# A change to a kernel

A Trainium2 kernel in raw Bass. Each change is traced through the code before it is run; then its result is given, and at the end why.

## The inputs

From the reference program:

~~~python
D_MODEL = 2048
BATCH = 1
SEQ = 1024
DEPTH = 1
DEC_BATCH = 8
DEC_SEQ = 16
PAST_LEN = 1024
CHUNK = 64
WINDOW = 128
WIN_CHUNKS = WINDOW // CHUNK
ATT_WIDTH = D_MODEL // 2
GLA_WIDTH = D_MODEL - ATT_WIDTH
HEAD_DIM = 64
N_HEADS = ATT_WIDTH // HEAD_DIM
N_KV = 4
GQA_REP = N_HEADS // N_KV
N_GLA = 4
GLA_DV = GLA_WIDTH // N_GLA
GLA_DK = GLA_DV // 2
GLA_KW = N_GLA * GLA_DK
GATE_RANK = 16
GATE_TAU = 16.0
EPS = 1e-6
ATT_SCALE = HEAD_DIM ** -0.5
ATT_CACHE = min(WINDOW, PAST_LEN)
IN_SIZES = (ATT_WIDTH, N_KV * HEAD_DIM, N_KV * HEAD_DIM, ATT_WIDTH,
            GLA_KW, GLA_KW, GLA_WIDTH, GLA_WIDTH, GATE_RANK)
IN_TOTAL = sum(IN_SIZES)
SPLITS = tuple(int(s) for s in np.cumsum(IN_SIZES)[:-1])
kernel_name = "hymba_swa_sink_gla_streaming_step"
_drawn_inputs = setup_inputs
def setup_inputs(seed: int = 0) -> dict:
    key = jax.random.key(seed)
    ks = jax.random.split(key, 16)
    f32 = jnp.float32
    nrm = jax.random.normal
    return {
        "x_prompt": nrm(ks[0], (BATCH, SEQ, D_MODEL), f32),
        "x_sample": nrm(ks[1], (DEC_BATCH, DEC_SEQ, D_MODEL), f32),
        "cache_k": nrm(ks[2], (DEPTH, DEC_BATCH, ATT_CACHE, N_KV, HEAD_DIM), f32),
        "cache_v": nrm(ks[3], (DEPTH, DEC_BATCH, ATT_CACHE, N_KV, HEAD_DIM), f32),
        "state_gla": nrm(ks[4], (DEPTH, DEC_BATCH, N_GLA, GLA_DK, GLA_DV), f32) * 0.5,
        "norm_g": 1.0 + 0.02 * nrm(ks[5], (DEPTH, D_MODEL), f32),
        "w_in": nrm(ks[6], (DEPTH, D_MODEL, IN_TOTAL), f32) * D_MODEL ** -0.5,
        "w_gate_up": nrm(ks[7], (DEPTH, GATE_RANK, GLA_KW), f32) * GATE_RANK ** -0.5,
        "b_gate": 0.1 * nrm(ks[8], (DEPTH, GLA_KW), f32),
        "q_norm_g": 1.0 + 0.02 * nrm(ks[9], (DEPTH, HEAD_DIM), f32),
        "k_norm_g": 1.0 + 0.02 * nrm(ks[10], (DEPTH, HEAD_DIM), f32),
        "sinks": 0.5 * nrm(ks[11], (DEPTH, N_HEADS), f32),
        "gla_norm_g": 1.0 + 0.02 * nrm(ks[12], (DEPTH, GLA_DV), f32),
        "w_out": nrm(ks[13], (DEPTH, ATT_WIDTH + GLA_WIDTH, D_MODEL), f32) * (ATT_WIDTH + GLA_WIDTH) ** -0.5,
    }
def setup_inputs(seed=0):
    import zlib
    import numpy as np
    out = dict(_drawn_inputs(seed))
    spreads = {}
    factors = {'q_norm_g': 64.0, 'sinks': 64.0, 'gla_norm_g': 23.926}
    for name, (base, spread) in spreads.items():
        noise = np.random.default_rng([zlib.crc32(name.encode()), seed]).standard_normal(out[name].shape)
        drawn = base * np.exp(spread * noise) if base else spread * noise
        out[name] = __import__('jax').numpy.asarray(drawn.astype(out[name].dtype))
    for name, factor in factors.items():
        out[name] = (out[name] * factor).astype(out[name].dtype)
    return out
~~~

## The kernel

This version passes the check below. Parts that the changes do not touch are left out, as marked.

~~~python
from contextlib import ExitStack
import concourse.bass as bass
from concourse import mybir
P = 128
D_MODEL = 2048
SEQ = 1024
DEC_BATCH = 8
DEC_SEQ = 16
CACHE = 128
HEAD_DIM = 64
N_HEADS = 16
N_KV = 4
GQA = N_HEADS // N_KV
N_GLA = 4
DK = 128
# ... lines 16 to 20 left out
TOK = SEQ + DEC_BATCH * DEC_SEQ
NT = TOK // P
NTP = SEQ // P
KT = D_MODEL // P
TN = 384
NG = TOK // TN
PAD = P
Q0, K0, V0, GA0, GQ0, GK0, GV0, GG0, LR0 = 0, 1024, 1280, 1536, 2560, 3072, 3584, 4608, 5632
IN_TOTAL = LR0 + RANK
# ... lines 30 to 36 stand in the diff
DEC_LEVELS = (8, 4, 2, 1)
F32 = mybir.dt.float32
F32R = mybir.dt.float32r
# ... lines 40 to 42 left out
AX = mybir.AxisListType
ds = bass.ds
# ... lines 45 to 52 left out
def project_in(nc, sem, dram):
    (x_p, x_s, cache_k, cache_v, state, norm_g, w_in, w_up, b_gate, qg, kg, sinks, gla_g, consts, tables,
     win_kp, win_vp, gla_p, win_ks, win_vs, gla_s, h_t, o_t) = dram
    with ExitStack() as ctx:
        def sb(name, shape, dt=F32):
            return ctx.enter_context(nc.sbuf_tensor(name, shape, dt))
# ... lines 59 to 61 left out
        w_hi = sb("w_hi", [P, KT, P], F32R)
        w_lo = sb("w_lo", [P, KT, P], F32R)
        xn = sb("xn", [P, D_MODEL])
        work = sb("work", [P, 9216])
        consts_sb = sb("consts_sb", [P, C_MASK0])
        tables_sb = sb("tables_sb", [P, M_ALL], U8)
        w_up_sb = sb("w_up_sb", [RANK + 1, N_GLA * DK])
        lr = sb("lr", [RANK + 1, P])
        sink_row = sb("sink_row", [P, N_HEADS])
        sink_dec = sb("sink_dec", [P, 2])
# ... lines 72 to 78 stand in the diff
        x_buf = [work[:, 0:D_MODEL], raw[:, :]]
        g_row = work[:, D_MODEL:2 * D_MODEL]
        ss, var, rstd = small[:, 0:2], small[:, 2:3], small[:, 3:4]
        stage = [xn[:, TN * n:TN * n + TN] for n in range(3)]
        tmp_a = xn[:, 3 * TN:4 * TN]
        tmp_b = xn[:, 4 * TN:5 * TN]
        banks = [ctx.enter_context(nc.psum_tensor(f"p1_{i}", [P, 512], F32)) for i in range(8)]
        acc = banks[0:3]
        xt_bank = banks[3:7]
        ss_bank = banks[7]
        ub = banks[3:8]
# ... lines 90 to 99 left out
        s_mh = sem("s_mh")
        s_whi = sem("s_whi")
# ... lines 102 to 105 left out
        s_store = [sem(f"s_store{i}") for i in range(3)]
# ... lines 107 to 111 left out
        s_sig = sem("s_sig")
        s_schain = sem("s_schain")
        s_zero = sem("s_zero")
        s_zst = sem("s_zst")
        s_tab = sem("s_tab")
# ... lines 117 to 124 left out
        sa_mk = sem("sa_mk")
        sa_neg = sem("sa_neg")
        sa_o = sem("sa_o")
        sa_out = sem("sa_out")
# ... lines 129 to 132 left out
        sa_st = sem("sa_st")
        sa_t = sem("sa_t")
        sa_v = sem("sa_v")
# ... lines 136 to 143 stand in the diff
        sb_ks = sem("sb_ks")
        sb_kt = sem("sb_kt")
        sb_neg = sem("sb_neg")
        sb_new = sem("sb_new")
        sb_oc = sem("sb_oc")
        sb_pc = sem("sb_pc")
        sb_pr = sem("sb_pr")
        sb_pt = sem("sb_pt")
        sb_s = sem("sb_s")
        sb_w = sem("sb_w")
        sb_xc = sem("sb_xc")
        sb_xt = sem("sb_xt")
# ... lines 156 to 181 left out
        sl_o = sem("sl_o")
        sl_og = sem("sl_og")
# ... lines 184 to 190 stand in the diff
        sl_up = sem("sl_up")
        sl_v = sem("sl_v")
# ... lines 193 to 195 left out
        sl_zz = sem("sl_zz")
        block = ctx.enter_context(nc.Block())
# ... lines 198 to 204 stand in the diff
            sp.dma_start(consts_sb[:, :], consts[:, 0:C_MASK0]).then_inc(s_const, 16)
            sp.dma_start(g_row, norm_g[0:1, :].to_broadcast([P, D_MODEL])).then_inc(s_const, 16)
            for half in range(2):
                rows = slice(half * HEAD_DIM, half * HEAD_DIM + HEAD_DIM)
                sp.dma_start(gq_col[rows, 0:1], qg.rearrange("a d -> d a")).then_inc(s_const, 16)
                sp.dma_start(gq_col[rows, 1:2], kg.rearrange("a d -> d a")).then_inc(s_const, 16)
            def load_x(t, slot, src):
                sp.wait_ge(s_xn, t + 1)
                sp.dma_start(x_buf[slot], src).then_inc(s_x[slot], 16)
# ... lines 214 to 254 left out
            sp.wait_ge(s_zst, 16 * (GA0 - K0) // P)
            old = CACHE - DEC_SEQ
            sp.dma_start(win_ks[:, 0:old, :], cache_k[:, DEC_SEQ:CACHE, :]).then_inc(s_win, 16)
            sp.dma_start(win_vs[:, 0:old, :], cache_v[:, DEC_SEQ:CACHE, :]).then_inc(s_win, 16)
            sp.wait_ge(s_win, 32)
            for n in range(NG):
                sp.wait_ge(s_store[n], 16 * (N_ITEMS + 1))
        def wait_acc(eng, j, n):
            if n == NG - 1:
                eng.wait_ge(s_wfree, 4 * j + 8)
            else:
                eng.wait_ge(s_acc, 2 * j + (n + 1))
        def split(pool, j, n=P):
# ... lines 268 to 275 stand in the diff
        a_q = work[:, 0:1024].rearrange("p (c n) -> p c n", c=8)
        a_k = work[:, 1024:2048].rearrange("p (g n) -> p g n", g=N_KV)
# ... lines 278 to 285 left out
        def attend_pe(pe, t):
# ... lines 287 to 293 left out
            def scores(g):
                pe.wait_ge(sa_q, 16 * t + 16)
                pe.wait_ge(sa_k, 32 * t + 32)
                pe.wait_ge(sa_max, 16 * t + (4 * g + 1))
                for half in range(2):
                    rows = slice(half * HEAD_DIM, half * HEAD_DIM + HEAD_DIM)
                    for i in range(2):
                        mm = pe.matmul(bank_s[half][:, i * 256:i * 256 + 256],
                                       a_q[rows, 2 * g + i, :], a_k[rows, g, :], start=True, stop=True)
                    mm.then_inc(sa_s, 1)
            def turn(g):
                pe.wait_ge(sa_p, 16 * t + (4 * g + 4))
                pe.wait_ge(sa_pt, 8 * t + (2 * g + 1))
                pe.wait_ge(sa_vtok, t + 1)
                for kt in range(2):
                    for r in range(GQA):
                        mm = pe.transpose(bank_t[kt][:, r * P:r * P + P], a_p[:, r, kt * P:kt * P + P], ident)
                    mm.then_inc(sa_t, 1)
            def outputs(g):
                pe.wait_ge(sa_pt, 8 * t + (2 * g + 3))
                pe.wait_ge(sa_out, 4 * t + (g + 1))
                for kt in range(2):
                    mm = pe.matmul(bank_o[0:HEAD_DIM, :], a_vtok[:, kt, g * HEAD_DIM:g * HEAD_DIM + HEAD_DIM],
                                   a_pt[:, kt, :], start=(kt == 0), stop=(kt == 1))
                mm.then_inc(sa_o, 1)
# ... lines 319 to 324 left out
        class attend_act:
            def __init__(self, act):
                self.act = act
            def load(self, t):
# ... lines 329 to 331 left out
                for half in range(2):
                    act.dma_start(a_k[half * HEAD_DIM:half * HEAD_DIM + HEAD_DIM, :, :],
                                  h_t[K0:V0, ds(t * P, 2 * P)].rearrange("(g p) n -> p g n", p=HEAD_DIM))\
                       .then_inc(sa_k, 16)
                act.dma_start(a_v, h_t[V0:GA0, ds(t * P, 2 * P)].rearrange("(c p) n -> p c n", p=P))\
                   .then_inc(sa_v, 16)
# ... lines 338 to 349 stand in the diff
                act.wait_ge(sa_neg, 4 * t + (g + 1))
                act.activation(a_es, a_sk, ACT.Exp).then_inc(sa_e, 1)
                for r in range(GQA):
                    act.activation(a_p[:, r, :], a_p[:, r, :], ACT.Exp, bias=a_neg[:, r:r + 1],
                                   accum_out=a_sum[:, r:r + 1]).then_inc(sa_e, 1)
            def copy_probs(self, t, g):
                for kt in range(2):
                    self.act.wait_ge(sa_t, 8 * t + (2 * g + kt + 1))
                    self.act.activation(a_pt[:, kt, :], bank_t[kt][:, :], ACT.Copy).then_inc(sa_pt, 1)
# ... lines 359 to 366 left out
            def tile(self, t):
                def part_0():
                    self.act.wait_ge(sa_vtr, t + 1)
                    self.act.activation(a_vtok, bank_t[0][:, :].rearrange("p (k n) -> p k n", k=2), ACT.Copy)\
                        .then_inc(sa_vtok, 1)
                    self.exps(t, 0)
                    self.copy_probs(t, 0)
                    self.exps(t, 1)
                def part_1():
                    self.copy_out(t, 0)
                    self.copy_probs(t, 1)
                    self.exps(t, 2)
                    self.copy_out(t, 1)
                    self.copy_probs(t, 2)
                    self.exps(t, 3)
# ... lines 382 to 389 left out
            def __init__(self, dve):
                self.dve = dve
            def first(self):
                self.dve.sem_inc(sa_max, 1)
                self.dve.sem_inc(sa_mk, 1)
                self.dve.wait_ge(sa_mask, 16)
# ... lines 396 to 421 left out
                def part_0():
                    self.softmax(t, 0)
                    self.softmax(t, 1)
                def part_1():
                    self.softmax(t, 2)
                    self.softmax(t, 3)
# ... lines 428 to 432 left out
        l_q, l_k = work[:, 0:512], work[:, 512:1024]
# ... lines 434 to 449 left out
        def linear_stages(pe, t, dec=False):
# ... lines 451 to 458 left out
            def values():
                pe.wait_ge(sl_v, 16 * t + 16)
                pe.wait_ge(sl_on, 4 * t + 1)
                for c in range(8):
                    mm = pe.transpose(ub[1 + c // 4][:, (c % 4) * P:(c % 4) * P + P], l_v[:, c * P:c * P + P], ident)
# ... lines 464 to 470 stand in the diff
                    hs = slice(h * P, h * P + P)
                    mm = pe.matmul(ub[0][:, hs], l_k[:, hs], l_q[:, hs], start=True, stop=True)
                mm.then_inc(sl_dg, 1)
            def keys():
                pe.wait_ge(sl_zz, NZ * t + 2)
                pe.wait_ge(sl_og, 4 * t + 1)
                for h in range(N_GLA):
                    mm = pe.transpose(ub[3][:, h * P:h * P + P], l_z[0][:, h * P:h * P + P], ident)
                mm.then_inc(sl_kt, 1)
# ... lines 480 to 491 left out
            def outputs():
# ... lines 493 to 509 left out
            def turn():
                pe.wait_ge(sl_up, 4 * t + 5)
                for c in range(8):
                    if c % 2 == 0:
                        pe.wait_ge(sl_on, 4 * t + (c // 2 + 2))
                    mm = pe.transpose(ub[3 + c // 4][:, (c % 4) * P:(c % 4) * P + P], l_o[:, c * P:c * P + P], ident)
                    if c % 4 == 3:
                        mm.then_inc(sl_gt, 1)
            return logits, values, diagonal, keys, level, outputs, turn
        def linear_pe(pe, t):
            logits, values, diagonal, keys, level, outputs, turn = linear_stages(pe, t)
            stages = {2: lambda: (logits(), values()), 5: diagonal, 12: keys,
                      34: lambda: level(len(LEVELS) - 1), 38: outputs, 46: turn}
            for i in range(len(LEVELS) - 1):
                stages[13 + 3 * i] = lambda i=i: level(i)
            return stages
        class linear_act:
            def __init__(self, act):
                self.act = act
            def load(self, t):
                act = self.act
                cols = ds(t * P + PAD, P)
                act.dma_start(lr[0:RANK, :], h_t[LR0:IN_TOTAL, cols]).then_inc(sl_lr, 16)
                act.dma_start(four(l_q), h_t[GQ0:GK0, cols].rearrange("(c p) n -> p c n", p=P)).then_inc(sl_q, 16)
                act.dma_start(four(l_k), h_t[GK0:GV0, cols].rearrange("(c p) n -> p c n", p=P)).then_inc(sl_k, 16)
                act.dma_start(l_v.rearrange("p (c n) -> p c n", c=8),
# ... lines 536 to 542 stand in the diff
                act.dma_start(l_og[:, 0:2], consts[:, 0:2]).then_inc(sl_st, 16)
                self.load(0)
                act.sem_inc(sl_og, 1)
            def exp(self, t, i, out, in_, scale):
                self.act.activation(out, in_, ACT.Exp, scale=scale / TAU).then_inc(sl_ex, 1)
            def gates(self, t, dec=False):
                act = self.act
                act.wait_ge(sl_log, t + 1)
                act.activation(l_e[0], ub[0][:, :], ACT.Abs).then_inc(sl_a, 1)
                act.wait_ge(sl_a, 3 * t + 1)
                act.activation(l_e[0], l_e[0], ACT.Exp, scale=-1.0).then_inc(sl_a, 1)
# ... lines 554 to 565 left out
            def keys(self, t):
                self.act.wait_ge(sl_kt, t + 1)
                self.act.activation(l_ktok, ub[3][:, :], ACT.Copy).then_inc(sl_ktok, 1)
# ... lines 569 to 599 left out
            def tile(self, t):
                def part_0():
                    self.gates(t)
                    self.level(t, 0, LEVELS[0])
                    self.keys(t)
                    self.level(t, 1, LEVELS[1])
                def part_1():
                    for i in range(2, 6):
                        self.level(t, i, LEVELS[i])
# ... lines 609 to 614 left out
                return part_0, part_1, part_2
        class linear_dve:
            def __init__(self, dve):
# ... lines 618 to 625 stand in the diff
                dve.wait_ge(sl_ini, 3)
                dve.sem_inc(sl_up, 1)
                dve.sem_inc(sl_on, 1)
            def distance(self, t, i, n, at):
# ... lines 630 to 633 left out
                dve.tensor_tensor(l_e[i % 2].rearrange("p (m n) -> p m n", n=n), b,
                                  b[:, :, at:at + 1].to_broadcast([P, 4 * P // n, n]), ALU.subtract).then_inc(sl_d, 1)
            def copy_diagonal(self, t):
                dve = self.dve
                dve.wait_ge(sl_dg, t + 1)
                dve.nop(nofuse=True)
# ... lines 640 to 647 stand in the diff
                dve.wait_ge(sl_la, t + 1)
                m = M_SCAN_DEC if dec else M_SCAN
                dve.tensor_tensor_scan(l_b, tables_sb[:, m:m + 512], l_e[1], 0.0, ALU.mult, ALU.add)\
                   .then_inc(sl_b, 1)
                dve.wait_ge(sl_b, t + 1)
                n = DEC_SEQ if dec else P
# ... lines 654 to 660 stand in the diff
                dve.wait_ge(sl_ex, NZ * t + 2)
                dve.wait_ge(sl_k, 16 * t + 16)
                dve.tensor_tensor(l_z[0], l_k, l_e[1], ALU.mult).then_inc(sl_zz, 1)
# ... lines 664 to 709 left out
                def part_0():
                    self.gates(t)
                    self.level(t, 0, LEVELS[0])
                    self.level(t, 1, LEVELS[1])
                    self.take(t, 0, LEVELS[0])
                def part_1():
                    for i in range(2, 6):
                        self.level(t, i, LEVELS[i])
                        self.take(t, i - 1, LEVELS[i - 1])
# ... lines 719 to 726 left out
        T = NTP
# ... lines 728 to 777 left out
            def load(h):
                act.dma_start(d_s[h % 2].rearrange("p (s e) -> p s e", s=DEC_BATCH),
                              state[:, h].rearrange("s d e -> d s e")).then_inc(sd_in[h % 2], 16)
# ... lines 781 to 834 left out
        def update(dve, h):
            for s in range(DEC_BATCH):
# ... lines 837 to 839 left out
                dve.scalar_tensor_tensor(out=sh, in0=sh, scalar=l_eb[:, m:m + 1],
                                         in1=d_bank[s // 2][:, (s % 2) * DV:(s % 2) * DV + DV],
                                         op0=ALU.mult, op1=ALU.add).then_inc(sd_up, 1)
        KEYS = CACHE + DEC_SEQ
# ... lines 844 to 851 stand in the diff
        b_ptn = work[0:DEC_SEQ, 3392:3648]
        b_vnew = work[0:DEC_SEQ, 3648:3904]
        b_qb = work[:, 3904:4032].rearrange("p (g n) -> p g n", g=2)
        b_vb = work[:, 4032:4064].rearrange("p (c n) -> p c n", c=2)
        b_o = work[0:HEAD_DIM, 4064:6112].rearrange("p (h n) -> p h n", h=N_HEADS)
        b_ex = [work[:, 6112 + 256 * i:6368 + 256 * i] for i in range(4)]
# ... lines 858 to 886 stand in the diff
                    for half in range(2):
                        rows = slice(half * HEAD_DIM, half * HEAD_DIM + HEAD_DIM)
# ... lines 889 to 990 stand in the diff
            split(pool, 0, RANK)
            with pool.Fori(1, 1 + N_ITEMS) as j:
                split(pool, j)
        @block.scalar
        def _(act):
            act.sem_inc(s_wfree, 4)
            act.sem_inc(s_staged, 3)
            act.wait_ge(s_const, 16 * 6)
            def x_tile(t, slot, m):
                act.wait_ge(s_x[slot], m)
# ... lines 1001 to 1019 left out
            def item_silu(j, n):
                wait_acc(act, j, n)
                act.wait_ge(s_staged, j * NG + (n + 3))
                act.activation(tmp_a, acc[n][:, 0:TN], ACT.Exp, scale=-1.0).then_inc(s_sig, 1)
            def nothing(j, n):
                pass
            def item(j, before, now, unit=(lambda: None, lambda: None, lambda: None)):
                before(j - 1, 2)
                unit[0]()
                now(j, 0)
                unit[1]()
                now(j, 1)
                unit[2]()
            act.sem_inc(s_ssq, 1)
            item(1, nothing, item_norm_b)
# ... lines 1035 to 1057 stand in the diff
            with pe.Fori(0, NT) as t:
                pe.wait_ge(s_xn, t + 3)
                for b in range(4):
# ... lines 1061 to 1065 left out
            def item(j, cols, norm=False, norm_before=False, stages={}):
                for n in range(NG):
                    pe.wait_ge(s_staged, NG * j + (n + 1))
                    for k in range(KT):
# ... lines 1070 to 1077 left out
                        tok = slice(n * TN, n * TN + TN)
# ... lines 1079 to 1087 left out
            def sum_squares(j, n):
                pe.wait_ge(s_sq, (j - 1) * NG + (n + 1))
                pe.wait_ge(s_v, (j - 1) * NG + (n + 1))
                pe.matmul(ss_bank[:, 0:TN], ones_pair, tmp_a, start=True, stop=True).then_inc(s_ssq, 1)
            pe.wait_ge(s_xlo, 4 * NT + 4)
            item(0, RANK)
            item(1, P, norm=True)
# ... lines 1095 to 1109 stand in the diff
            dve.sem_inc(s_v, 1)
            dve.sem_inc(s_xlo, 4)
            dve.wait_ge(s_const, 16 * 6)
            dve.tensor_scalar(gq_col[:, 0:1], gq_col[:, 0:1], HEAD_DIM ** -0.5, None, ALU.mult)\
               .then_inc(s_nchain, 1)
            def x_tile(t, slot):
# ... lines 1116 to 1119 left out
                dve.scalar_tensor_tensor(out=xn[:, :], in0=x_buf[slot], scalar=rstd[:, 0:1],
                                         in1=g_row, op0=ALU.mult, op1=ALU.mult).then_inc(s_xn, 1)
                for b in range(4):
                    dve.wait_ge(s_xhi, 4 * t + (b + 1))
                    dst = x_lo[:, 4 * b:4 * b + 4, ds(t * P, P)]
# ... lines 1125 to 1131 left out
            dve.wait_ge(s_xt, 4 * NT + 4)
            dve.memset(xn[:, 5 * TN:5 * TN + PAD], 0.0).then_inc(s_zero, 1)
            def staging_free(j, n):
                dve.wait_ge(s_store[n], 16 * j)
            def done(ins):
                ins.then_inc(s_staged, 1)
            def plain(j, n, rows=P, first=False):
                wait_acc(dve, j, n)
# ... lines 1140 to 1145 stand in the diff
                    dve.tensor_scalar(tmp_b, ss_bank[:, 0:TN], 1.0 / HEAD_DIM, EPS, ALU.mult, ALU.add)\
                       .then_inc(s_v, 1)
                    dve.wait_ge(s_sd, (j - 1) * NG + (n + 1))
                    staging_free(j, n)
                    dve.reciprocal(stage[n], tmp_b).then_inc(s_nchain, 1)
                    dve.wait_ge(s_nchain, (j - 1) * NG + (n + 2))
                    done(dve.scalar_tensor_tensor(out=stage[n], in0=acc[n][:, 0:TN],
                                                  scalar=gq_col[:, which:which + 1], in1=stage[n],
# ... lines 1154 to 1161 stand in the diff
                dve.wait_ge(s_schain, base + 2)
                staging_free(j, n)
                done(dve.tensor_tensor(stage[n], acc[n][:, 0:TN], tmp_a, ALU.mult))
            def item(j, before, now, unit=(lambda: None, lambda: None, lambda: None)):
                before(j - 1, 2)
                unit[0]()
                now(j, 0)
                unit[1]()
                now(j, 1)
                unit[2]()
# ... lines 1172 to 1177 left out
            n_q = (K0 - Q0) // P
            with dve.Fori(2, 1 + n_q) as j:
                item(j, q, q)
# ... lines 1181 to 1202 stand in the diff
        def sb(name, shape, dt=F32):
            return ctx.enter_context(nc.sbuf_tensor(name, shape, dt))
        m_hi = sb("m_hi", [P, KT, TOK], F32R)
        m_lo = sb("m_lo", [P, KT, TOK], F32R)
        w_raw = sb("wo_raw", [P, KT, WCH])
        w_hi = sb("wo_hi", [P, KT, WCH], F32R)
# ... lines 1209 to 1212 left out
        acc = [ctx.enter_context(nc.psum_tensor(f"p2_{i}", [P, 512], F32)) for i in range(3)]
# ... lines 1214 to 1350 left out
def hybrid_step(nc, x_p, x_s, cache_k, cache_v, state, norm_g, w_in, w_up, b_gate, qg, kg, sinks, gla_g, w_out,
                consts, tables, y_p, y_s, win_kp, win_vp, gla_p, win_ks, win_vs, gla_s):
    flat = "a b t g d -> (a b) t (g d)"
    h_t = nc.dram_tensor("h_t", [IN_TOTAL, PAD + TOK], F32, kind="Internal").ap()
    o_t = nc.dram_tensor("o_t", [D_MODEL, TOK], F32, kind="Internal").ap()
    x_p = x_p.rearrange("a t d -> (a t) d")
    x_s = x_s.rearrange("b t d -> (b t) d")
    with ExitStack() as ctx:
        def sem(name):
            return ctx.enter_context(nc.semaphore(name))
# ... lines 1361 to 1411 left out
~~~

## The check

Each version is built for the chip and then run in the instruction-level simulator with its race detector on. The run must end, and the outputs must be finite and agree with the reference within bounds. A version can fail by a data race, a semaphore race, a deadlock, NaN or inf, wrong values, a read of memory that it has not written, or a refusal by the build. The simulator fills memory that was never written with NaN and refuses most reads of bytes that still belong to an earlier tile. The race detector takes semaphore waits and drains, with what follows from them, as order. Queue order serves between TensorE's matmuls and transposes, except in the row-tile case below; on another engine it does not order a compute instruction's write after an earlier compute instruction's read, whatever the distance. It also counts as data races, when nothing orders them, two engines on one PSUM bank and 32-partition quadrant, reads included; two matmuls from different row tiles of one tiling mode into one bank and quadrant; and two Pool instructions in which different Q7 cores both read or both write the same 16 partitions, the cores being counted from each operand's start partition. A wait on an engine's compute instruction covers its earlier compute instructions. Most reads of SBUF or PSUM bytes last written under another tensor's name are refused, padding included.

## Change 1, to the kernel above

~~~diff
--- before.py
+++ after.py
@@ -30,7 +30,9 @@
 N_QK = (V0 - Q0) // P
 N_PLAIN = (GA0 - Q0 + GG0 - GQ0) // P
 N_ITEMS = (IN_TOTAL - RANK) // P
-J_GLA = 1 + N_PLAIN + NTP
+J_ATT = 1 + (GA0 - Q0) // P
+J_DEC = J_ATT + NTP
+J_GLA = 1 + N_PLAIN
 WCH = 256
 NCH = D_MODEL // WCH
 LEVELS = (64, 32, 16, 8, 4, 2, 1)
@@ -72,7 +74,8 @@
         gq_col = sb("gq_col", [P, 2])
         gn_col = sb("gn_col", [P, 2])
         small = sb("small", [P, 96])
-        mhalf = sb("mhalf", [P, 4])
+        mhalf = sb("mhalf", [P, 1])
+        zeros = sb("zeros", [P, P])
         ident = consts_sb[:, C_IDENT:C_IDENT + P]
         ones_pair = consts_sb[:, C_PAIR:C_PAIR + P]
         seq_col = consts_sb[:, C_SEQ:C_SEQ + DEC_BATCH]
@@ -136,8 +139,8 @@
         sa_vtok = sem("sa_vtok")
         sa_vtr = sem("sa_vtr")
         sb_av = sem("sb_av")
-        sb_ck = [sem(f"sb_ck{i}") for i in range(2)]
-        sb_cv = [sem(f"sb_cv{i}") for i in range(2)]
+        sb_ck = sem("sb_ck")
+        sb_cv = sem("sb_cv")
         sb_dv = sem("sb_dv")
         sb_e = sem("sb_e")
         sb_in = sem("sb_in")
@@ -184,7 +187,6 @@
         sl_on = sem("sl_on")
         sl_p = sem("sl_p")
         sl_q = sem("sl_q")
-        sl_qs = sem("sl_qs")
         sl_rs = sem("sl_rs")
         sl_sq = sem("sl_sq")
         sl_st = sem("sl_st")
@@ -198,7 +200,7 @@
         w_v = w_in.rearrange("(k p) n -> p k n", p=P)
         def w_raw(k, n):
             return raw[:, k * P:k * P + 4 * P].rearrange("p (k n) -> p k n", k=4)[:, :, 0:n]
-        RUNS = [(1, 13, Q0), (13, 1 + N_PLAIN, GQ0), (1 + N_PLAIN, J_GLA, GA0), (J_GLA, 1 + N_ITEMS, GG0)]
+        RUNS = [(1, J_ATT, Q0), (J_ATT, J_GLA, GQ0), (J_GLA, J_GLA + 8, GA0), (J_GLA + 8, 1 + N_ITEMS, GG0)]
         @block.sync
         def _(sp):
             sp.dma_start(work[:, 2 * D_MODEL:2 * D_MODEL + M_ALL], tables).then_inc(s_tload, 16)
@@ -268,8 +270,8 @@
             for k in range(0, KT, 4):
                 pool.wait_ge(s_w[k // 4], 16 * j + 16)
                 pool.wait_ge(s_wfree, 4 * j + (k // 4 + 1))
-                pool.nop(nofuse=True)
-                pool.tensor_copy(w_hi[:, k:k + 4, 0:n], w_raw(k, n)).then_inc(s_whi, 1)
+                pool.tensor_tensor(w_hi[:, k:k + 4, 0:n], w_raw(k, n), zeros[:, 0:n].unsqueeze(1)
+                                   .to_broadcast([P, 4, n]), ALU.add).then_inc(s_whi, 1)
                 pool.wait_ge(s_whi, 4 * j + (k // 4 + 1))
                 pool.tensor_tensor(w_lo[:, k:k + 4, 0:n], w_raw(k, n), w_hi[:, k:k + 4, 0:n].bitcast(F32),
                                    ALU.subtract).then_inc(s_wready, 1)
@@ -338,12 +340,12 @@
             def first(self):
                 self.act.sem_inc(sa_pt, 1)
                 self.act.sem_inc(sa_out, 1)
-                for n in range(NG):
-                    self.act.wait_ge(s_store[n], 16 * 13)
-                self.act.wait_ge(s_zst, 16 * (GA0 - K0) // P)
                 self.act.dma_start(a_mask, consts[:, C_MASK0:C_ALL].rearrange("p (m n) -> p m n", m=2))\
                     .then_inc(sa_mask, 16)
                 self.act.dma_start(a_o[:, 0:2], consts[0:HEAD_DIM, 0:2]).then_inc(sa_st, 16)
+                for n in range(NG):
+                    self.act.wait_ge(s_store[n], 16 * J_ATT)
+                self.act.wait_ge(s_zst, 16 * (GA0 - K0) // P)
                 self.load(0)
             def exps(self, t, g):
                 act = self.act
@@ -464,7 +466,7 @@
                     if c % 4 == 3:
                         mm.then_inc(sl_vtr, 1)
             def diagonal():
-                pe.wait_ge(sl_qs, t + 1)
+                pe.wait_ge(sl_q, 16 * t + 16)
                 pe.wait_ge(sl_k, 16 * t + 16)
                 pe.wait_ge(sl_la, t + 1)
                 for h in range(N_GLA):
@@ -536,7 +538,6 @@
                               h_t[GV0:GG0, cols].rearrange("(c p) n -> p c n", p=P)).then_inc(sl_v, 16)
             def first(self):
                 act = self.act
-                act.wait_ge(sa_st, 16 * (4 * NTP + 1))
                 act.wait_ge(sl_ini, 3)
                 for n in range(NG):
                     act.wait_ge(s_store[n], 16 * (1 + N_PLAIN))
@@ -618,8 +619,7 @@
                 self.dve = dve
             def first(self):
                 dve = self.dve
-                dve.wait_ge(sa_out, 4 * NTP + 1)
-                dve.wait_ge(sa_mk, NTP + 1)
+                dve.wait_ge(sb_w, 16 * 5)
                 dve.memset(l_s, 0.0).then_inc(sl_ini, 1)
                 dve.memset(l_att, 0.0).then_inc(sl_ini, 1)
                 dve.memset(lr[:, :], 1.0).then_inc(sl_ini, 1)
@@ -640,8 +640,6 @@
                 dve.copy_predicated(l_att, tables_sb[:, M_DIAG:M_DIAG + 512], ub[0][:, :]).then_inc(sl_dcp, 1)
             def gates(self, t, dec=False):
                 dve = self.dve
-                dve.wait_ge(sl_q, 16 * t + 16)
-                dve.tensor_scalar(l_q, l_q, DK ** -0.5, None, ALU.mult).then_inc(sl_qs, 1)
                 dve.wait_ge(sl_a, 3 * t + 3)
                 dve.scalar_tensor_tensor(out=l_e[1], in0=ub[0][:, :], scalar=0.0, in1=l_e[0], op0=ALU.min,
                                          op1=ALU.subtract).then_inc(sl_la, 1)
@@ -654,7 +652,7 @@
                 self.distance(t, -1, n, n - 1)
                 self.copy_diagonal(t)
                 dve.wait_ge(sl_ex, NZ * t + 1)
-                dve.wait_ge(sl_qs, t + 1)
+                dve.wait_ge(sl_q, 16 * t + 16)
                 dve.tensor_tensor(l_qe, l_q, l_e[0], ALU.mult).then_inc(sl_zz, 1)
                 s = (DEC_LEVELS if dec else LEVELS)[0]
                 self.distance(t, 0, 2 * s, s - 1)
@@ -844,8 +842,8 @@
         b_q = work[:, 0:1024].rearrange("p (g r n) -> p g r n", g=2, r=GQA)
         b_kn = work[:, 1024:1280].rearrange("p (c n) -> p c n", c=2)
         b_vn = work[:, 1280:1536].rearrange("p (c n) -> p c n", c=2)
-        b_ck = [work[:, 1536:1792], work[:, 1792:2048]]
-        b_cv = [work[:, 2048:2304], work[:, 2304:2560]]
+        b_ck = work[:, 1536:1792]
+        b_cv = work[:, 2048:2304]
         b_ks = work[:, 2560:2848].rearrange("p (g n) -> p g n", g=2)
         b_p = work[:, 2848:3136].rearrange("p (g n) -> p g n", g=2)
         b_ptc = work[:, 3136:3392]
@@ -858,29 +856,25 @@
         b_kp = work[:, 7136:7392].rearrange("p (c n) -> p c n", c=2)
         b_vp = work[:, 7392:7648].rearrange("p (c n) -> p c n", c=2)
         b_mx, b_mn, b_neg, b_sk, b_es, b_sum, b_den = (small[:, 8 + 2 * i:10 + 2 * i] for i in range(7))
-        kb, vb, sb_, pb, nb, ob = banks[0:6]
-        def sequences(eng, body, last):
-            with eng.Fori(0, DEC_BATCH // 2 - 1) as i:
-                for slot in range(2):
-                    body(2 * i + slot, slot, 16 * i + 16, False)
-            for slot in range(2):
-                body(DEC_BATCH - 2 + slot, slot, 16 * (DEC_BATCH // 2), True)
-        def cached_pe(pe):
-            pe.wait_ge(sb_in, 16 * 8)
-            pe.wait_ge(sl_og, 4 * NT + 1)
-            for i, x in enumerate((b_kp, b_vp, b_kn, b_vn)):
-                for c in range(2):
-                    mm = pe.transpose(ub[i][:, c * P:c * P + P], x[:, c, :], ident)
-                mm.then_inc(sb_xt, 1)
-            pe.wait_ge(sb_xc, 4)
-            def body(b, slot, m, last):
-                pe.wait_ge(sb_ck[slot], m)
+        kb, vb, sb_, pb, nb = ub
+        ob = sb_
+        def cached_pe(pe, b, first=False):
+            def exports():
+                pe.wait_ge(sb_in, 16 * 8)
+                pe.wait_ge(sa_out, 4 * NTP + 1)
+                for i, x in enumerate((b_kp, b_vp, b_kn, b_vn)):
+                    for c in range(2):
+                        mm = pe.transpose(ub[i][:, c * P:c * P + P], x[:, c, :], ident)
+                    mm.then_inc(sb_xt, 1)
+            def keys():
+                pe.wait_ge(sb_ck, 16 * b + 16)
                 pe.wait_ge(sb_new, b + 1)
                 for gp in range(2):
-                    pe.transpose(kb[:, gp * P:gp * P + P], b_ck[slot][:, gp * P:gp * P + P], ident)
+                    pe.transpose(kb[:, gp * P:gp * P + P], b_ck[:, gp * P:gp * P + P], ident)
                 for c in range(2):
                     mm = pe.transpose(vb[0:DEC_SEQ, c * P:c * P + P], b_vb[:, c, :], ident)
                 mm.then_inc(sb_kt, 1)
+            def scores():
                 pe.wait_ge(sb_ks, b + 1)
                 pe.nop(nofuse=True)
                 for gp in range(2):
@@ -889,102 +883,127 @@
                         mm = pe.matmul(sb_[rows, gp * KEYS:gp * KEYS + KEYS], b_qb[rows, gp, :], b_ks[rows, gp, :],
                                        start=True, stop=True)
                 mm.then_inc(sb_s, 1)
+            def turn():
                 pe.wait_ge(sb_pr, 2 * b + 2)
                 for gp in range(2):
-                    pe.transpose(pb[:, gp * P:gp * P + P], b_p[:, gp, 0:CACHE], ident)
+                    mm = pe.transpose(pb[:, gp * P:gp * P + P], b_p[:, gp, 0:CACHE], ident)
+                mm.then_inc(sb_pt, 1)
                 for gp in range(2):
                     mm = pe.transpose(nb[0:DEC_SEQ, gp * P:gp * P + P], b_p[:, gp, CACHE:KEYS], ident)
                 mm.then_inc(sb_pt, 1)
-                pe.wait_ge(sb_cv[slot], m)
-                pe.wait_ge(sb_pc, b + 1)
-                pe.wait_ge(sb_oc, b + 1)
+            def outputs():
+                pe.wait_ge(sb_cv, 16 * b + 16)
+                pe.wait_ge(sb_pc, 2 * b + 2)
                 for g in range(N_KV):
                     cols = slice((g // 2) * P + (g % 2) * HEAD_DIM, (g // 2) * P + (g % 2) * HEAD_DIM + HEAD_DIM)
                     dims = slice(g * HEAD_DIM, g * HEAD_DIM + HEAD_DIM)
-                    pe.matmul(ob[0:HEAD_DIM, dims], b_cv[slot][:, dims], b_ptc[:, cols], start=True, stop=False)
+                    pe.matmul(ob[0:HEAD_DIM, dims], b_cv[:, dims], b_ptc[:, cols], start=True, stop=False)
                     mm = pe.matmul(ob[0:HEAD_DIM, dims], b_vnew[:, dims], b_ptn[:, cols], start=False, stop=True)
                 mm.then_inc(sb_av, 1)
-            sequences(pe, body, None)
-        def cached_act(act):
-            q_v = h_t[Q0:K0, PAD + SEQ:PAD + TOK].rearrange("(g f r d) n -> f d g r n", g=2, f=2, r=GQA)
-            for half in range(2):
-                for gp in range(2):
-                    act.dma_start(b_q[half * HEAD_DIM:half * HEAD_DIM + HEAD_DIM, gp], q_v[half][:, gp])\
+            def first_keys():
+                exports()
+                pe.wait_ge(sb_xc, 4)
+                keys()
+            return {12: first_keys if first else keys, 20: scores, 32: turn, 42: outputs}
+        class cached_act:
+            def __init__(self, act):
+                self.act = act
+            def load(self, b, which):
+                dst, src, s = ((b_ck, cache_k, sb_ck), (b_cv, cache_v, sb_cv))[which]
+                self.act.dma_start(dst, src[ds(b, 1)].rearrange("a t n -> (a t) n")).then_inc(s, 16)
+            def first(self):
+                act = self.act
+                act.wait_ge(sa_st, 16 * (4 * NTP + 1))
+                q_v = h_t[Q0:K0, PAD + SEQ:PAD + TOK].rearrange("(g f r d) n -> f d g r n", g=2, f=2, r=GQA)
+                for half in range(2):
+                    for gp in range(2):
+                        act.dma_start(b_q[half * HEAD_DIM:half * HEAD_DIM + HEAD_DIM, gp], q_v[half][:, gp])\
+                           .then_inc(sb_in, 16)
+                for x, row, col in ((b_kn, K0, PAD + SEQ), (b_vn, V0, PAD + SEQ),
+                                    (b_kp, K0, PAD + SEQ - P), (b_vp, V0, PAD + SEQ - P)):
+                    act.dma_start(x, h_t[row:row + 256, col:col + P].rearrange("(c p) n -> p c n", p=P))\
                        .then_inc(sb_in, 16)
-            for x, row, col in ((b_kn, K0, PAD + SEQ), (b_vn, V0, PAD + SEQ),
-                                (b_kp, K0, PAD + SEQ - P), (b_vp, V0, PAD + SEQ - P)):
-                act.dma_start(x, h_t[row:row + 256, col:col + P].rearrange("(c p) n -> p c n", p=P))\
-                   .then_inc(sb_in, 16)
-            def load(b, slot):
-                act.dma_start(b_ck[slot], cache_k[ds(b, 1)].rearrange("a t n -> (a t) n")).then_inc(sb_ck[slot], 16)
-                act.dma_start(b_cv[slot], cache_v[ds(b, 1)].rearrange("a t n -> (a t) n")).then_inc(sb_cv[slot], 16)
-            load(0, 0)
-            load(1, 1)
-            for i in range(4):
-                act.wait_ge(sb_xt, i + 1)
-                act.activation(b_ex[i], ub[i][:, 0:256], ACT.Copy).then_inc(sb_xc, 1)
-            act.wait_ge(sb_xc, 4)
-            act.dma_start(win_kp, b_ex[0]).then_inc(sb_w, 16)
-            act.dma_start(win_vp, b_ex[1]).then_inc(sb_w, 16)
-            act.dma_start(win_ks[:, CACHE - DEC_SEQ:CACHE, :], b_ex[2]).then_inc(sb_w, 16)
-            act.dma_start(win_vs[:, CACHE - DEC_SEQ:CACHE, :], b_ex[3]).then_inc(sb_w, 16)
-            act.sem_inc(sb_oc, 1)
-            def body(b, slot, m, last):
-                act.wait_ge(sb_kt, b + 1)
-                act.activation(b_ks[:, :, 0:CACHE], kb[:, 0:256].rearrange("p (g n) -> p g n", g=2), ACT.Copy)
-                act.activation(b_vnew, vb[0:DEC_SEQ, 0:256], ACT.Copy).then_inc(sb_ks, 1)
-                act.wait_ge(sb_neg, b + 1)
-                act.activation(b_es, b_sk, ACT.Exp)
-                for gp in range(2):
-                    act.activation(b_p[:, gp, :], sb_[:, gp * KEYS:gp * KEYS + KEYS], ACT.Exp,
-                                   bias=b_neg[:, gp:gp + 1], accum_out=b_sum[:, gp:gp + 1]).then_inc(sb_e, 1)
-                act.wait_ge(sb_pt, b + 1)
-                act.activation(b_ptc, pb[:, 0:256], ACT.Copy)
-                act.activation(b_ptn, nb[0:DEC_SEQ, 0:256], ACT.Copy).then_inc(sb_pc, 1)
-                act.wait_ge(sb_av, b + 2)
-                act.activation(b_o[:, :, ds(b * DEC_SEQ, DEC_SEQ)],
-                               ob[0:HEAD_DIM, 0:256].rearrange("p (h n) -> p h n", h=N_HEADS), ACT.Copy)\
-                   .then_inc(sb_oc, 1)
-                if not last:
-                    load(b + 2, slot)
-            sequences(act, body, None)
-            act.wait_ge(sb_oc, DEC_BATCH + 1)
-            act.dma_start(o_t[0:D_MODEL // 2, SEQ:TOK].rearrange("(h d) n -> d h n", d=HEAD_DIM), b_o)\
-               .then_inc(sb_w, 16)
-            act.wait_ge(sb_w, 16 * 5)
-        def cached_dve(dve):
-            dve.wait_ge(sb_in, 16 * 8)
-            dve.sem_inc(sb_av, 1)
-            def body(b, slot, m, last):
-                tok = ds(b * DEC_SEQ, DEC_SEQ)
-                dve.wait_ge(sb_av, b + 1)
-                dve.tensor_copy(b_qb.rearrange("p g (r n) -> p g r n", r=GQA), b_q[:, :, :, tok])
-                dve.tensor_copy(b_vb, b_vn[:, :, tok])
-                dve.tensor_copy(b_ks[:, :, CACHE:KEYS], b_kn[:, :, tok]).then_inc(sb_new, 1)
-                dve.wait_ge(sb_s, b + 1)
-                dve.tensor_reduce(b_mx, sb_[:, 0:2 * KEYS].rearrange("p (g n) -> p g n", g=2), AX.X, ALU.max)\
-                   .then_inc(sb_dv, 1)
-                dve.wait_ge(sb_dv, 5 * b + 1)
-                dve.tensor_tensor(b_mn, b_mx, sink_dec[:, :], ALU.max).then_inc(sb_dv, 1)
-                dve.wait_ge(sb_dv, 5 * b + 2)
-                dve.tensor_scalar(b_neg, b_mn, -1.0, None, ALU.mult).then_inc(sb_dv, 1)
-                dve.wait_ge(sb_dv, 5 * b + 3)
-                dve.tensor_tensor(b_sk, sink_dec[:, :], b_neg, ALU.add).then_inc(sb_neg, 1)
-                dve.wait_ge(sb_e, 2 * b + 2)
-                dve.tensor_tensor(b_den, b_sum, b_es, ALU.add).then_inc(sb_dv, 1)
-                dve.wait_ge(sb_dv, 5 * b + 4)
-                dve.reciprocal(b_den, b_den).then_inc(sb_dv, 1)
-                dve.wait_ge(sb_dv, 5 * b + 5)
-                for gp in range(2):
-                    dve.tensor_scalar(b_p[:, gp, :], b_p[:, gp, :], b_den[:, gp:gp + 1], None, ALU.mult)\
-                       .then_inc(sb_pr, 1)
-            sequences(dve, body, None)
+                self.load(0, 0)
+                self.load(0, 1)
+                act.wait_ge(sa_mk, NTP + 1)
+                for i in range(4):
+                    act.wait_ge(sb_xt, i + 1)
+                    act.activation(b_ex[i], ub[i][:, 0:256], ACT.Copy).then_inc(sb_xc, 1)
+                act.wait_ge(sb_xc, 4)
+                act.dma_start(win_kp, b_ex[0]).then_inc(sb_w, 16)
+                act.dma_start(win_vp, b_ex[1]).then_inc(sb_w, 16)
+                act.dma_start(win_ks[:, CACHE - DEC_SEQ:CACHE, :], b_ex[2]).then_inc(sb_w, 16)
+                act.dma_start(win_vs[:, CACHE - DEC_SEQ:CACHE, :], b_ex[3]).then_inc(sb_w, 16)
+            def sequence(self, b):
+                act = self.act
+                more = not (type(b) is int and b == DEC_BATCH - 1)
+                def part_0():
+                    act.wait_ge(sb_kt, b + 1)
+                    act.activation(b_ks[:, :, 0:CACHE], kb[:, 0:256].rearrange("p (g n) -> p g n", g=2), ACT.Copy)
+                    act.activation(b_vnew, vb[0:DEC_SEQ, 0:256], ACT.Copy).then_inc(sb_ks, 1)
+                    if more:
+                        self.load(b + 1, 0)
+                    act.wait_ge(sb_neg, b + 1)
+                    act.activation(b_es, b_sk, ACT.Exp)
+                    for gp in range(2):
+                        act.activation(b_p[:, gp, :], sb_[:, gp * KEYS:gp * KEYS + KEYS], ACT.Exp,
+                                       bias=b_neg[:, gp:gp + 1], accum_out=b_sum[:, gp:gp + 1]).then_inc(sb_e, 1)
+                    act.wait_ge(sb_pt, 2 * b + 1)
+                    act.activation(b_ptc, pb[:, 0:256], ACT.Copy).then_inc(sb_pc, 1)
+                    act.wait_ge(sb_pt, 2 * b + 2)
+                    act.activation(b_ptn, nb[0:DEC_SEQ, 0:256], ACT.Copy).then_inc(sb_pc, 1)
+                    act.wait_ge(sb_av, b + 2)
+                    act.activation(b_o[:, :, ds(b * DEC_SEQ, DEC_SEQ)],
+                                   ob[0:HEAD_DIM, 0:256].rearrange("p (h n) -> p h n", h=N_HEADS), ACT.Copy)\
+                       .then_inc(sb_oc, 1)
+                    if more:
+                        self.load(b + 1, 1)
+                return part_0, lambda: None, lambda: None
+            def last(self):
+                self.act.wait_ge(sb_oc, DEC_BATCH)
+                self.act.dma_start(o_t[0:D_MODEL // 2, SEQ:TOK].rearrange("(h d) n -> d h n", d=HEAD_DIM), b_o)\
+                    .then_inc(sb_w, 16)
+                self.act.wait_ge(sb_w, 16 * 5)
+        class cached_dve:
+            def __init__(self, dve):
+                self.dve = dve
+            def first(self):
+                self.dve.wait_ge(sb_in, 16 * 8)
+                self.dve.sem_inc(sb_av, 1)
+            def sequence(self, b):
+                dve = self.dve
+                def part_0():
+                    tok = ds(b * DEC_SEQ, DEC_SEQ)
+                    dve.wait_ge(sb_av, b + 1)
+                    dve.tensor_copy(b_qb.rearrange("p g (r n) -> p g r n", r=GQA), b_q[:, :, :, tok])
+                    dve.tensor_copy(b_vb, b_vn[:, :, tok])
+                    dve.tensor_copy(b_ks[:, :, CACHE:KEYS], b_kn[:, :, tok]).then_inc(sb_new, 1)
+                    dve.wait_ge(sb_s, b + 1)
+                    dve.tensor_reduce(b_mx, sb_[:, 0:2 * KEYS].rearrange("p (g n) -> p g n", g=2), AX.X, ALU.max)\
+                       .then_inc(sb_dv, 1)
+                    dve.wait_ge(sb_dv, 5 * b + 1)
+                    dve.tensor_tensor(b_mn, b_mx, sink_dec[:, :], ALU.max).then_inc(sb_dv, 1)
+                    dve.wait_ge(sb_dv, 5 * b + 2)
+                    dve.tensor_scalar(b_neg, b_mn, -1.0, None, ALU.mult).then_inc(sb_dv, 1)
+                    dve.wait_ge(sb_dv, 5 * b + 3)
+                    dve.tensor_tensor(b_sk, sink_dec[:, :], b_neg, ALU.add).then_inc(sb_neg, 1)
+                def part_1():
+                    dve.wait_ge(sb_e, 2 * b + 2)
+                    dve.tensor_tensor(b_den, b_sum, b_es, ALU.add).then_inc(sb_dv, 1)
+                    dve.wait_ge(sb_dv, 5 * b + 4)
+                    dve.reciprocal(b_den, b_den).then_inc(sb_dv, 1)
+                    dve.wait_ge(sb_dv, 5 * b + 5)
+                    for gp in range(2):
+                        dve.tensor_scalar(b_p[:, gp, :], b_p[:, gp, :], b_den[:, gp:gp + 1], None, ALU.mult)\
+                           .then_inc(sb_pr, 1)
+                return part_0, part_1, lambda: None
         @block.gpsimd
         def _(pool):
             pool.memset(mhalf[:, :], -0.5).then_inc(s_mh, 1)
+            pool.memset(zeros[:, :], 0.0).then_inc(s_mh, 1)
             pool.wait_ge(s_tload, 16)
             pool.tensor_copy(tables_sb[:, :], work[:, 2 * D_MODEL:2 * D_MODEL + M_ALL]).then_inc(s_tables, 1)
-            pool.wait_ge(s_mh, 1)
+            pool.wait_ge(s_mh, 2)
             with pool.Fori(0, NT) as t:
                 pool.wait_ge(s_var, t + 1)
                 pool.tensor_tensor(rstd, var, mhalf[:, 0:1], ALU.pow).then_inc(s_rstd, 1)
@@ -1035,23 +1054,29 @@
             with act.Fori(2, 1 + N_QK) as j:
                 item(j, item_norm_b, item_norm_b)
             item(1 + N_QK, item_norm_b, nothing)
-            with act.Fori(2 + N_QK, 1 + N_PLAIN) as j:
-                item(j, nothing, nothing)
+            item(2 + N_QK, nothing, nothing)
             attend = attend_act(act)
             act.wait_ge(s_tab, 16 * 21)
             act.wait_ge(s_tables, 1)
             attend.first()
-            item(1 + N_PLAIN, nothing, item_silu, attend.tile(0))
-            with act.Fori(2 + N_PLAIN, J_GLA - 1) as j:
-                item(j, item_silu, item_silu, attend.tile(j - (1 + N_PLAIN)))
-            item(J_GLA - 1, item_silu, item_silu, attend.tile(NTP - 1))
+            with act.Fori(J_ATT, J_DEC - 1) as j:
+                item(j, nothing, nothing, attend.tile(j - J_ATT))
+            item(J_DEC - 1, nothing, nothing, attend.tile(NTP - 1))
+            cached = cached_act(act)
+            cached.first()
+            with act.Fori(J_DEC, J_GLA - 1) as j:
+                item(j, nothing, nothing, cached.sequence(j - J_DEC))
+            item(J_GLA - 1, nothing, nothing, cached.sequence(DEC_BATCH - 1))
+            cached.last()
             linear = linear_act(act)
             linear.first()
-            with act.Fori(J_GLA, 1 + N_ITEMS) as j:
+            item(J_GLA, nothing, item_silu, linear.tile(0))
+            with act.Fori(J_GLA + 1, J_GLA + NTP) as j:
                 item(j, item_silu, item_silu, linear.tile(j - J_GLA))
+            with act.Fori(J_GLA + NTP, 1 + N_ITEMS) as j:
+                item(j, item_silu, item_silu)
             item_silu(N_ITEMS, 2)
             decode_act(act, linear)
-            cached_act(act)
         @block.tensor
         def _(pe):
             pe.wait_ge(s_const, 16 * 6)
@@ -1095,15 +1120,18 @@
             with pe.Fori(2, 1 + N_QK) as j:
                 item(j, P, norm=True, norm_before=True)
             item(1 + N_QK, P, norm_before=True)
-            with pe.Fori(2 + N_QK, 1 + N_PLAIN) as j:
+            item(2 + N_QK, P)
+            pe.wait_ge(s_tab, 16 * 21)
+            with pe.Fori(J_ATT, J_DEC) as j:
+                item(j, P, stages=attend_pe(pe, j - J_ATT))
+            item(J_DEC, P, stages=cached_pe(pe, 0, True))
+            with pe.Fori(J_DEC + 1, J_GLA) as j:
+                item(j, P, stages=cached_pe(pe, j - J_DEC))
+            with pe.Fori(J_GLA, J_GLA + NTP) as j:
+                item(j, P, stages=linear_pe(pe, j - J_GLA))
+            with pe.Fori(J_GLA + NTP, 1 + N_ITEMS) as j:
                 item(j, P)
-            pe.wait_ge(s_tab, 16 * 21)
-            with pe.Fori(1 + N_PLAIN, J_GLA) as j:
-                item(j, P, stages=attend_pe(pe, j - (1 + N_PLAIN)))
-            with pe.Fori(J_GLA, 1 + N_ITEMS) as j:
-                item(j, P, stages=linear_pe(pe, j - J_GLA))
             decode_pe(pe)
-            cached_pe(pe)
         @block.vector
         def _(dve):
             dve.sem_inc(s_xn, 2)
@@ -1140,6 +1168,10 @@
                 if not first:
                     staging_free(j, n)
                 done(dve.tensor_copy(stage[n][0:rows, :], acc[n][0:rows, 0:TN]))
+            def scaled(j, n):
+                wait_acc(dve, j, n)
+                staging_free(j, n)
+                done(dve.tensor_scalar(stage[n], acc[n][:, 0:TN], DK ** -0.5, None, ALU.mult))
             def normed(which):
                 def run(j, n):
                     dve.wait_ge(s_ssq, (j - 1) * NG + (n + 2))
@@ -1154,8 +1186,8 @@
                                                   op0=ALU.mult, op1=ALU.mult))
                 return run
             def silu(j, n):
-                base = (j - (1 + N_PLAIN)) * (2 * NG) + 2 * n
-                dve.wait_ge(s_sig, (j - (1 + N_PLAIN)) * NG + (n + 1))
+                base = (j - J_GLA) * (2 * NG) + 2 * n
+                dve.wait_ge(s_sig, (j - J_GLA) * NG + (n + 1))
                 dve.tensor_scalar(tmp_a, tmp_a, 1.0, None, ALU.add).then_inc(s_schain, 1)
                 dve.wait_ge(s_schain, base + 1)
                 dve.reciprocal(tmp_a, tmp_a).then_inc(s_schain, 1)
@@ -1181,22 +1213,31 @@
             item(n_q + 1, q, k)
             item(n_q + 2, k, k)
             item(n_q + 3, k, plain)
-            with dve.Fori(n_q + 4, 1 + N_PLAIN) as j:
-                item(j, plain, plain)
+            item(n_q + 4, plain, plain)
             attend = attend_dve(dve)
             dve.wait_ge(s_tab, 16 * 21)
             dve.wait_ge(s_tables, 1)
             attend.first()
-            item(1 + N_PLAIN, plain, silu, attend.tile(0))
-            with dve.Fori(2 + N_PLAIN, J_GLA) as j:
-                item(j, silu, silu, attend.tile(j - (1 + N_PLAIN)))
+            n_gq = (GK0 - GQ0) // P
+            item(J_ATT, plain, scaled, attend.tile(0))
+            with dve.Fori(J_ATT + 1, J_ATT + n_gq) as j:
+                item(j, scaled, scaled, attend.tile(j - J_ATT))
+            item(J_ATT + n_gq, scaled, plain, attend.tile(n_gq))
+            with dve.Fori(J_ATT + n_gq + 1, J_DEC) as j:
+                item(j, plain, plain, attend.tile(j - J_ATT))
+            cached = cached_dve(dve)
+            cached.first()
+            with dve.Fori(J_DEC, J_GLA) as j:
+                item(j, plain, plain, cached.sequence(j - J_DEC))
             linear = linear_dve(dve)
             linear.first()
-            with dve.Fori(J_GLA, 1 + N_ITEMS) as j:
+            item(J_GLA, plain, silu, linear.tile(0))
+            with dve.Fori(J_GLA + 1, J_GLA + NTP) as j:
                 item(j, silu, silu, linear.tile(j - J_GLA))
+            with dve.Fori(J_GLA + NTP, 1 + N_ITEMS) as j:
+                item(j, silu, silu)
             silu(N_ITEMS, 2)
             decode_dve(dve, linear)
-            cached_dve(dve)
 def project_out(nc, sem, dram):
     x_p, x_s, w_out, h_t, o_t, y_p, y_s = dram
     with ExitStack() as ctx:
~~~

### Trace

1. Diff in order.
- Constants: J_ATT = 13, J_DEC = 21, J_GLA = 29.
- `mhalf` goes from 4 columns to 1; `zeros` [P,P] is new.
- `sb_ck` and `sb_cv` become single semaphores; `sl_qs` goes.
- RUNS has its bounds rewritten.
- The Pool split copies through `tensor_tensor` with `zeros`, and its nop goes.
- `attend_act.first` issues its DMAs before its store waits.
- PE `diagonal` waits on `sl_q`; `linear_*.first` waits change; the DVE scaling of `l_q` goes.
- Cached attention gets single buffers, banks `ub` (3 to 7) with `ob = sb_`, and is spread as stages over items 21 to 28.
- Item sequences change on ACT, PE and DVE, with new `scaled`.

2. Indices. N_PLAIN = (1536+2048)/128 = 28 and N_ITEMS = 44. RUNS is (1,13),(13,29),(29,37),(37,45), the same numbers as before. ACT: 2..10, 11, 12, 13..19, 20, 21..27, 28, 29, 30..36, 37..44. PE covers 11, 12, 13..20, 21, 22..28, 29..36, 37..44. DVE: 9, 10, 11, 12, 13, 14..16, 17, 18..20, 21..28, 29, 30..36, 37..44. No item is skipped or doubled. Attention tiles run 0..7, sequences 0..7 and GLA tiles 0..7 on all three engines.

3. Are the right rows scaled? GQ0 rows are items 13..16 (n_gq = 4). Item 13 runs `scaled` for n=0,1; items 14..16 run scaled before and now; item 17 runs scaled(16,2), then plain. The K rows stay unscaled. Decode loads the same rows, so the removed multiply in `gates(dec=True)` is also made up for.

4. Pool split. `zeros` is filled by Pool, and `pool.wait_ge(s_mh, 2)` needs both memsets. The add rounds to F32R on output as the copy did; the following subtract still waits on `s_whi`. All operands are SBUF, legal for Pool. The middle-dimension broadcast steps 0 in a free dimension. SBUF grows by about half a KiB; the full total cannot be formed from the printed lines. Any other uses of `mhalf` would stand in lines not printed; the printed one takes column 0.

5. Could `attend.first` deadlock? DVE `first` waits `sa_mask` 16 before plain(12,2). ACT now issues that DMA before waiting `s_store[2]` at 16*13, which needs items 0..12 including (12,2). DVE gets `sa_mask`, then item 13 stages (12,2), the store lands, and ACT loads. The cycle is open. Does the earlier DMA into `work` collide with the x phase? ACT's normalisation work through item 10 interlocks with DVE work that follows the x tiles, and ACT waits `s_tables`. The offset of `a_mask` is not printed.

6. Entry into decode. ACT waits `sa_st` 528, which follows every attention output, then loads `b_q` and the rest, whose h_t rows were covered by the 16*13 store wait. `sa_mk` 9 comes before ACT writes `b_ex`. Could DVE's last mask instruction touch bytes that the earlier DMAs take? The regions of lines 278 to 285 and the instruction are left out; no printed line shows an overlap. PE exports wait `sb_in` 128 and `sa_out` 33 before writing banks 3 to 6.

7. Sequence b=0. DVE `part_0` waits `sb_av` 1 (its own increment) and gives `sb_new` 1. PE step 12: exports, `sb_xc` 4, `sb_ck` 16, `sb_new` 1, then `sb_kt` 1. ACT copies and gives `sb_ks` 1, then loads key 1, whose buffer PE has left. Step 20: scores, `sb_s` 1. DVE runs `sb_dv` 1,2,3 and `sb_neg` 1. ACT gives `sb_e` 2. DVE now(21,0), then `part_1` gives `sb_pr` 2. Step 32: `sb_pt` 1,2. ACT gives `sb_pc` 1,2. Step 42: `sb_cv` 16, outputs, `sb_av` 2. ACT waits 0+2 and gives `sb_oc` 1. For b=4: `sb_ck` 80, `sb_pc` 10, `sb_av` 6. For b=7: `sb_oc` 8, matching the last wait; the int b skips the loads.

8. Does spreading it over an item deadlock? PE item j, group n needs staging (j-1,n). DVE stages (j-1,2) before `part_0`, so PE reaches step 20 without further staging. `part_1` follows now(j,0), whose accumulator is complete after group 0. ACT owes no staging work here. Turn at 32 needs `part_1`, reachable. No cycle.

9. Does `ob = sb_` race in bank 5? Scores(b) are read by DVE (before `sb_neg`) and ACT (before `sb_pc`). PE outputs wait `sb_pc` 2b+2, later on ACT, so both reads are behind. ACT reads `ob` before giving `sb_ks` b+2, which scores(b+1) wait for. Accumulation: each group starts with start=True and finishes before the next; the Trainium skill on PSUM says a first matmul clears bits, not data, so completed columns survive. Bank 5 is clean.

10. Other banks and buffers. ACT reads `pb` (bank 6) while PE writes `nb` (bank 7): separate banks, which the PSUM page allows. `kb` and `vb` reads finish before `sb_ks`, which PE waits for in scores(b), ahead of keys(b+1). `b_p` is rewritten by ACT after `sb_neg`, behind PE's turn. `b_vnew` and `b_ptn` are rewritten after `sb_av`. `b_cv` reloads after `sb_av` b+2. One load at a time is outstanding on each of `sb_ck` and `sb_cv`, so the DMA page's warning on shared semaphores does not bite. `b_mx`, `b_neg` and `b_den` rewrites are separated by `sb_dv`, `sb_e` and `sb_av`. Bank 7 as `ss_bank` ended with item 11, and PE item 12 waits for that staging.

11. Leaving decode. DVE waits `sb_w` 80: four window stores and the `o_t` store, five in all, so only full completion passes. That last store follows all eight sequences, hence every b_ read. The memsets give `sl_ini` 3, ACT then writes GLA buffers; the removed `sa_st` and `sa_out` waits are implied. ACT next waits `s_store` 16*29; (28,2) is staged by DVE after `first`, before its tile unit. `silu` base from J_GLA = 29 equals the old value. First silu needs `s_staged` 90, met by (28,2).

12. `sl_qs` removal. The printed readers of `l_q`, PE `diagonal` and DVE `l_qe`, each wait `sl_q` 16*t+16. Decode now ends each engine; its own closing waits are not printed, but the old `cached_act` followed it with immediate DMA writes into `work`.

13. Forecast: no fault was found. The riskiest new access is the shared score and output bank, closed by `pe.wait_ge(sb_pc, 2 * b + 2)` one way and `sb_ks` the other. What remains is unseen: the mask region and any other uses of `mhalf`. A pass is expected.

Verdict before the run: it passes the check (chance of passing: 77 in 100).

### Result

The version passed the check.

## Why change 1 passed

A near version failed with a data race:

~~~text
RaceCondition: Single-core race (core 0)
WRITE(work) without proper synchronization with prior op READ(work) which is DVE instruction #698, but this WRITE is only synchronized with DVE instructions through #696.
Prior Instruction I-4548 : DVE TensorCopy out=[dt.float32@work_set+5632:[[9216, 128], [1, 256]]] in=[dt.float32@work_set+5888:[[9216, 128], [1, 256]]]  update:S[sa_mk]++1
Current Instruction I-997 : ACT Activation wait:S[sb_xt]>=1 out=[dt.float32@work_set+6112:[[9216, 128], [1, 256]]] in=[dt.float32@p1_3_set:[[512, 128], [1, 256]], 0, 1, 0] func=ActivationFunctionType.Copy  update:S[sb_xc]++1
~~~

From that version to this one:

~~~diff
--- before.py
+++ after.py
@@ -858,5 +858,5 @@
         b_mx, b_mn, b_neg, b_sk, b_es, b_sum, b_den = (small[:, 8 + 2 * i:10 + 2 * i] for i in range(7))
         kb, vb, sb_, pb, nb = ub
-        ob = kb
+        ob = sb_
         def cached_pe(pe, b, first=False):
             def exports():
@@ -926,4 +926,5 @@
                 self.load(0, 0)
                 self.load(0, 1)
+                act.wait_ge(sa_mk, NTP + 1)
                 for i in range(4):
                     act.wait_ge(sb_xt, i + 1)
~~~

The tightest place is the export area `b_ex`, which reuses columns of `work` that attention's last mask copy still reads. The near version's message gives the bytes: the DVE TensorCopy marked `S[sa_mk]++1` reads columns 5888 to 6143, and ACT's first export copy writes `b_ex[0]`, 6112 to 6367. They share 32 columns, 6112 to 6143.

The near version waited only for `sb_xt`. PE gives that after `sa_out` reaches 33, and the message puts the order obtained at DVE #696, while the copy is #698. So attention's outputs being finished did not cover the copy, which stands later in the DVE's queue than the instructions that order reaches.

This version adds `act.wait_ge(sa_mk, NTP + 1)`. One starting increment plus one per tile for eight tiles makes 9, so the last copy is done. `b_o`, columns 4064 to 6111, also overlaps the copy's range and is written later by ACT, behind the same wait.

In the kernel before the change, `linear_dve.first` held `dve.wait_ge(sa_mk, NTP + 1)` and cached decode came last. The change removes that line and moves decode directly behind attention.

The deciding rule comes from the message and the stated check: a write needs a wait that covers the earlier read on another engine.

The trace in hindsight. The forecast was right. Step 6 decided it, naming the line: "`sa_mk` 9 comes before ACT writes `b_ex`". It did not establish which bytes that wait guards, since the mask copy's lines are left out; the message supplies the overlap of 32 columns. Step 13 ranked the bank 5 reuse as riskiest instead; its two ordering lines do hold. Steps 5, 6 and 12 rested partly on left-out lines (the offset of `a_mask`, the mask copy, decode's closing waits), and step 4 on there being no unseen use of `mhalf` that the change breaks; the pass settles these for the check, not for a chip. Step 11 omits the removed `sa_mk` wait, which ACT's new wait and `sb_w` 80 cover.

To carry over. When a phase is moved directly behind another that shares its scratch tensor, check that each first write waits for the earlier phase's last read of those columns, including a housekeeping copy that the wait on the outputs does not cover, and that a removed wait on that copy reappears on the engine that now writes first.
